# A change to a kernel

A Trainium2 kernel in raw Bass. Each change is traced through the code before it is run; then its result is given, and at the end why.

## The inputs

From the reference program:

~~~python
D_MODEL = 1024
BATCH = 1
SEQ = 256
DEPTH = 1
DEC_BATCH = 1
DEC_SEQ = 1024
PAST_LEN = 256
GRID_W = 64
NA_HEADS = 8
NA_HEAD_DIM = D_MODEL // 16
NA_WIDTH = NA_HEADS * NA_HEAD_DIM
NA_KH = 8
NA_KW = 16
POOL_WINDOWS = (2, 4, 8, 16)
POOL_GROUPS = 4
POOL_WIDTH = D_MODEL // 4
POOL_GROUP_DIM = POOL_WIDTH // POOL_GROUPS
CONV_WIDTH = D_MODEL // 4
CONV_K = 31
N_BRANCH = 3
N_IN = 3 * NA_WIDTH + POOL_WIDTH + 2 * CONV_WIDTH + N_BRANCH * D_MODEL
FFN_HIDDEN = ((8 * D_MODEL + 3 * 256 - 1) // (3 * 256)) * 256
N_MOD = 6
EPS = 1e-6
NEG_INF = -1e30
kernel_name = "hybrid_na_pool_conv_prefix_dit_step"
_drawn_inputs = setup_inputs
def setup_inputs(seed: int = 0) -> dict:
    key = jax.random.key(seed)
    ks = jax.random.split(key, 32)
    def nrm(k, shape, scale):
        return scale * jax.random.normal(k, shape, jnp.float32)
    D = D_MODEL
    kv_shape = (DEC_BATCH, DEPTH, PAST_LEN, NA_HEADS, NA_HEAD_DIM)
    return {
        "x_prompt": nrm(ks[0], (BATCH, SEQ, D), 1.0),
        "x_sample": nrm(ks[1], (DEC_BATCH, DEC_SEQ, D), 1.0),
        "cache_k": nrm(ks[2], kv_shape, 1.0),
        "cache_v": nrm(ks[3], kv_shape, 1.0),
        "c": nrm(ks[4], (DEC_BATCH, D), 1.0),
        "c_ctx": nrm(ks[5], (D,), 1.0),
        "w_mod": nrm(ks[6], (DEPTH, D, N_MOD * D), 0.5 * D ** -0.5),
        "b_mod": nrm(ks[7], (DEPTH, N_MOD * D), 0.02),
        "norm1_g": 1.0 + nrm(ks[8], (DEPTH, D), 0.05),
        "norm2_g": 1.0 + nrm(ks[9], (DEPTH, D), 0.05),
        "w_in": nrm(ks[10], (DEPTH, D, N_IN), D ** -0.5),
        "b_gate": nrm(ks[11], (DEPTH, N_BRANCH * D), 0.02),
        "rpb": nrm(ks[12], (DEPTH, NA_HEADS, 2 * NA_KH - 1, 2 * NA_KW - 1), 0.1),
        "w_oa": nrm(ks[13], (DEPTH, NA_WIDTH, D), NA_WIDTH ** -0.5),
        "w_pool": nrm(ks[14], (DEPTH, POOL_GROUPS, POOL_GROUP_DIM, POOL_GROUP_DIM), POOL_GROUP_DIM ** -0.5),
        "pool_scale": 1.0 + nrm(ks[15], (DEPTH, POOL_WIDTH), 0.05),
        "w_ob": nrm(ks[16], (DEPTH, POOL_WIDTH, D), POOL_WIDTH ** -0.5),
        "w_dw": nrm(ks[17], (DEPTH, CONV_K, CONV_WIDTH), CONV_K ** -0.5),
        "b_dw": nrm(ks[18], (DEPTH, CONV_WIDTH), 0.02),
        "conv_norm_g": 1.0 + nrm(ks[19], (DEPTH, CONV_WIDTH), 0.05),
        "conv_norm_b": nrm(ks[20], (DEPTH, CONV_WIDTH), 0.02),
        "w_oc": nrm(ks[21], (DEPTH, CONV_WIDTH, D), CONV_WIDTH ** -0.5),
        "w_out": nrm(ks[22], (DEPTH, D, D), D ** -0.5),
        "w_gu": nrm(ks[23], (DEPTH, D, 2 * FFN_HIDDEN), D ** -0.5),
        "w_down": nrm(ks[24], (DEPTH, FFN_HIDDEN, D), FFN_HIDDEN ** -0.5),
        "final_g": 1.0 + nrm(ks[25], (D,), 0.05),
    }
def setup_inputs(seed=0):
    import zlib
    import numpy as np
    out = dict(_drawn_inputs(seed))
    spreads = {}
    factors = {'cache_k': 6.071,
     'cache_v': 5.044,
     'norm2_g': 3.706,
     'b_gate': 8.0,
     'rpb': 64.0,
     'pool_scale': 7.856,
     'b_dw': 8.0,
     'conv_norm_g': 8.0,
     'conv_norm_b': 33.991}
    for name, (base, spread) in spreads.items():
        noise = np.random.default_rng([zlib.crc32(name.encode()), seed]).standard_normal(out[name].shape)
        drawn = base * np.exp(spread * noise) if base else spread * noise
        out[name] = __import__('jax').numpy.asarray(drawn.astype(out[name].dtype))
    for name, factor in factors.items():
        out[name] = (out[name] * factor).astype(out[name].dtype)
    return out
~~~

## The kernel

This version passes the check below. Parts that the changes do not touch are left out, as marked.

~~~python
import collections
from contextlib import ExitStack
import numpy as np
import concourse.bass as bass
from concourse import mybir
F32 = mybir.dt.float32
FR = mybir.dt.float32r
ACT = mybir.ActivationFunctionType
ALU = mybir.AluOpType
AX = mybir.AxisListType.X
P = 128
D = 1024
KD = D // P
LAT, CTX, PAST = 1024, 256, 256
T = LAT + CTX
NT = T // P
CHUNKS = ((0, 512), (512, LAT), (LAT, T))
HEADS, DH = 8, 64
NAW = HEADS * DH
KH, KW, GW = 8, 16, 64
ROWS = LAT // GW
# ... lines 22 to 24 left out
HID = 2816
BLOCKS = HID // (2 * P)
EPS = 1e-6
NEG = -1e30
N_IN = 3 * NAW + PW + 2 * CW + 3 * D
P_COL, A_COL, G_COL, GATE_COL = 3 * NAW, 3 * NAW + PW, 3 * NAW + PW + CW, 3 * NAW + PW + 2 * CW
OFF = {}
# ... lines 32 to 37 left out
CB = HALF + LAT + HALF + CTX + HALF
CV = LAT + HALF + CTX
CCTX = LAT + HALF
# ... lines 41 to 56 stand in the diff
    bm = g.cols[:, OFF["b_mod"] + a * KD:OFF["b_mod"] + b * KD]
    g.nc.vector.tensor_tensor(g.mod[:, a * KD:b * KD, :], source.rearrange("p (m j) -> p m j", j=2),
                              bm.rearrange("p (m j) -> p m j", j=1).broadcast_to([P, (b - a) * KD, 2]), ALU.add).then_inc(done, 1)
def mod_gain(g, n, gain, part, done):
    gv = g.cols[:, OFF[gain]:OFF[gain] + KD].rearrange("p (m j) -> p m j", j=1).broadcast_to([P, KD, 2])
    g.nc.vector.scalar_tensor_tensor(g.gain[:, n, :, :], g.mod[:, part * KD:(part + 1) * KD, :], 1.0, gv,
                                     ALU.add, ALU.mult).then_inc(done, 1)
class Pipe:
    def __init__(self, g, ctx):
        nc = g.nc
        sb = lambda name, shape, dt=F32: ctx.enter_context(nc.sbuf_tensor(name, shape, dt))
        sem = lambda name: ctx.enter_context(nc.semaphore(name))
        self.raw = sb("w_raw", [P, KD * P])
        self.hi = sb("w_hi", [P, 2, KD * P], FR)
        self.lo = sb("w_lo", [P, 2, KD * P], FR)
        self.raw_in, self.hi_ready, self.lo_ready = sem("w_raw_in"), sem("w_hi_ready"), sem("w_lo_ready")
PIECES = ((0, 0, 512, 0), (1, 0, 512, 512), (2, 0, CTX, LAT))
def padded(tok, lead, ctx_at):
    return lead + tok if tok < LAT else ctx_at
MIX_COLS = ([G_COL, A_COL, G_COL + P, A_COL + P, P_COL, P_COL + P]
            + [2 * NAW + i * P for i in range(4)] + [NAW + i * P for i in range(4)] + [i * P for i in range(4)])
MIX = len(MIX_COLS)
U_V, U_K, U_Q = 6, 10, 14
U_MEAN, U_VAR, U_POOL = 11, 12, 13
RING = 4
# ... lines 82 to 104 left out
    for part, (w, a) in enumerate(((wh, ah), (wh, al), (wl, ah))):
# ... lines 106 to 113 left out
def front_engines(g, W, held):
    nc = g.nc
    with ExitStack() as ctx:
        signals = []
        def sem(name):
            signals.append(held.enter_context(nc.semaphore(name)))
            return signals[-1]
        sb = lambda name, shape, dt=F32: ctx.enter_context(nc.sbuf_tensor(name, shape, dt))
# ... lines 122 to 126 left out
        late = sb("xT_then_mixers", [P, 2 * CV + 2 * PB + 2 * T + T + T])
        XT = late[:, 0:KD * T].rearrange("p (k t) -> p k t", k=KD)
        at = 0
# ... lines 130 to 133 left out
        conv, summed, evac = (v.rearrange("p (t n) -> p t n", t=2) for v in views[:3])
# ... lines 135 to 148 left out
        vt = sb("vt", [P, NT, P])
# ... lines 150 to 152 left out
        cached_kT = sb("cached_kT", [P, 4, PAST])
        wp = sb("wp", [P, 2, P])
        c_stack = nc.alloc_sbuf_tensor_at("silu_c_stack", [P, KD, P], FR, offset=aligned(nc.sbuf_base))
        mod_acc = sb("mod_acc", [P, 2, 2, 2 * P])
        normed = sb("normed0", [P, 3, CHUNKS[0][1]])
        tok = sb("tok_rstd0", [P, 2, NT])
# ... lines 159 to 165 left out
        ctx_turned, xt_ctx_ready, table_ready = sem("x_ctx_turned"), sem("xt_ctx_ready"), sem("sqrt_table_ready")
# ... lines 167 to 169 left out
        done, a_free, d_free = sem("mix_done"), sem("mix_free_act"), sem("mix_free_dve")
# ... lines 171 to 176 left out
        stored = (sem("evac_stored0"), sem("evac_stored1"))
        tok_stored, ck_stored, branch_stored = g.tok_stored, sem("ck_stored"), sem("mixer_branches_stored")
# ... lines 179 to 185 stand in the diff
        STEPS = 2 * KD
        modp = g.aux[:, 1, 0:2 * 3 * KD]
        banks = g.ps_all[:, 0:2, :]
        ctx_banks = (0, 1, 6, 7)
        RB = (g.ps_all[:, 2, :], g.ps_all[:, 3, :], g.ps_all[:, 5, 0:CTX])
        RB_TILES = ((0, 4), (4, 8), (8, 10))
        rows = g.ps_all[:, 4:8, :].rearrange("p b n -> p (b n)")
# ... lines 193 to 198 left out
        def after(n):
            return (d_free if by_vector(JOBS[n]) else a_free), freed(n)
# ... lines 201 to 203 left out
        def w_slot(u):
            if u == 2:
# ... lines 206 to 212 stand in the diff
            def load_w(u):
                if u:
                    sp.wait_ge(W.lo_ready, u)
                col = MIX_COLS[u] if u < MIX else GATE_COL + (u - MIX) * D
                sp.dma_start(W.raw[:, :].rearrange("p (k n) -> p k n", n=P), wv[:, :, col:col + P]).then_inc(W.raw_in, 48)
# ... lines 218 to 228 left out
            def load_inv(t):
                for half in range(2):
                    sp.dma_start(invs[t][half * 64:(half + 1) * 64, :],
                                 g.d["inv_count"][2 * t + half:2 * t + half + 1, :].broadcast_to([64, T])).then_inc(inv_in, 16)
            def store_rows(u):
                b = u % 2
                sp.wait_ge(a_free, copied(u))
                dst = g.d["qT"][u - U_Q, :, :] if u >= U_Q else g.d["kT"][u - U_K, :, 0:T]
                sp.dma_start(dst, evac[:, b, :]).then_inc(stored[b], 16)
            def store_tokens(u):
                sp.wait_ge(tok_ready, turns(u + 1))
                if u >= U_K:
                    col = (u - U_K) * P
# ... lines 242 to 251 stand in the diff
                if b <= LAT // P:
                    sp.dma_start(x_rows[:, a:b, :], g.d["x_sample"][a * P:b * P, :].rearrange("(t p) n -> p t n", p=P)).then_inc(x_in[n], 16)
# ... lines 254 to 516 left out
        def scalar(act):
            def split(u):
# ... lines 519 to 523 left out
                nc.scalar.activation(w_slot(u)[0], W.raw[:, :], ACT.Copy).then_inc(W.hi_ready, 1)
            def evacuate(u, c):
                n = JOB["unit", u, c]
                a, b = CHUNKS[c]
                ps = g.ps_all[:, n % RING, :]
                act.wait_ge(done, n + 1)
                if u in (0, 2):
                    if u == 2:
                        act.wait_ge(d_free, c + 1)
                    nc.scalar.activation(sig[:, a:b], ps[:, 0:b - a], ACT.Sigmoid).then_inc(a_free, 1)
                elif u in (4, 5):
                    for _, c0, w, tok in [p for p in PIECES if p[0] == c]:
                        at = padded(tok, 8, PCTX)
                        last = nc.scalar.activation(ppad[:, u - 4, at:at + w], ps[:, c0:c0 + w], ACT.Copy)
                    last.then_inc(a_free, 1)
                else:
                    if c == 0:
                        if u >= U_K + 2:
# ... lines 542 to 548 stand in the diff
                    if 0 not in parts:
                        return
                    act.wait_ge(turned, at + 1)
                    act.wait_ge(tok_stored, stored_tokens(u))
                    nc.scalar.activation(kt_ctx[:, :, :], flip[:, at % 2, 0:256].rearrange("p (t n) -> p t n", t=2), ACT.Copy).then_inc(tok_ready, 1)
                    return
                for part in parts:
                    a, b = V_PARTS[part]
                    act.wait_ge(turned, at + part + 1)
                    if part == 0 and u > U_V:
                        act.wait_ge(tok_stored, stored_tokens(u))
                    nc.scalar.activation(vt[:, a:b, :], flip[:, (at + part) % 2, 0:(b - a) * P].rearrange("p (t n) -> p t n", n=P), ACT.Copy).then_inc(tok_ready, 1)
            def cached_k_out():
                act.wait_ge(ck_turned, 1)
                for h in range(2):
                    nc.scalar.activation(cached_kT[:, 2 * h:2 * h + 2, :], flip[:, h, :].rearrange("p (a t) -> p a t", a=2), ACT.Copy).then_inc(ck_out, 1)
            def upper(n):
# ... lines 566 to 569 left out
                else:
# ... lines 571 to 574 left out
                    for p, q, j in token_pieces(a, b):
                        last = nc.scalar.activation(normed[:, n % 3, p - a:q - a], xn[:, f, p:q], ACT.Identity,
                                                    bias=g.mod[:, f, j:j + 1], scale=g.gain[:, 0, f, j:j + 1])
                    last.then_inc(act_scaled, 1)
                    act.wait_ge(act_scaled, n // 2 + 1)
                nc.scalar.activation(g.AH[:, f, a:b], normed[:, n % 3, 0:b - a], ACT.Copy).then_inc(ah_ready, 1)
# ... lines 581 to 587 left out
            def square_tile(t):
                src = x_rows[:, t, :] if t < LAT // P else x_ctx[:, t - LAT // P, :]
                if t:
                    act.wait_ge(sq_done, t)
                nc.scalar.activation(normed[:, :, :].rearrange("p b n -> p (b n)")[:, 0:D], src, ACT.Square,
                                     accum_out=tok[:, 0, t:t + 1]).then_inc(sq_done, 1)
# ... lines 594 to 650 left out
            for u in range(MIX):
# ... lines 652 to 676 left out
                if u == U_POOL:
                    for t in range(2):
                        for c in range(3):
# ... lines 680 to 682 left out
                            nc.scalar.activation(ppad[:, t, a:b], g.ps_all[:, n % RING, 0:b - a], ACT.Copy,
                                                 scale=g.cols[:, OFF["pool_scale"] + t:OFF["pool_scale"] + t + 1]).then_inc(a_free, 1)
                    split(u + 2)
                if u == 15:
                    for t in range(2):
                        act.wait_ge(ln_step, 1 + 2 * (t + 1))
                        for n, at in ((LAT, 0), (CTX, CCTX)):
                            x = conv[:, t, at:at + n]
                            nc.scalar.activation(x, x, ACT.Silu, bias=g.cols[:, OFF["cn_b"] + t:OFF["cn_b"] + t + 1],
                                                 scale=g.cols[:, OFF["cn_g"] + t:OFF["cn_g"] + t + 1]).then_inc(silu_ready, 1)
            act.wait_ge(mod_used, NG)
            nc.scalar.activation(g.mod[:, 2 * KD:5 * KD, :], modp.rearrange("p (m j) -> p m j", j=2), ACT.Copy).then_inc(mod_out, 1)
        def vector(dve):
# ... lines 696 to 834 left out
            both = mod_cols.rearrange("p (m s j) -> p m s j", s=2, j=2)
# ... lines 836 to 901 left out
            pool.wait_ge(sq_ready, 2)
            nc.gpsimd.tensor_tensor(sig[:, :], sig[:, :], square, ALU.add).then_inc(sq_summed, 1)
# ... lines 904 to 923 stand in the diff
BESIDE = 21
TURN, TIMES = 2, 3
STEPS = HEADS * QT
STEPS_END = STEPS + TIMES
# ... lines 928 to 936 left out
class Gates:
    def __init__(self, g, ctx, W):
        sem = lambda name: ctx.enter_context(g.nc.semaphore(name))
# ... lines 940 to 942 left out
        self.rows = g.nc.dram_tensor("gates", (GATES, P, T), F32, kind="Internal").ap()
def attention_engines(g, G, sem, front):
# ... lines 945 to 947 left out
    with ExitStack() as ctx:
# ... lines 949 to 972 stand in the diff
        scored, max_step, max_ready, past_ready, local_ready, sum_step, sum_ready, normal = (
            sem("scored"), sem("max_step"), sem("max_ready"), sem("past_exp_ready"), sem("local_exp_ready"), sem("sum_step"), sem("sum_ready"), sem("normalised"))
        t_done, p_hi, p_lo = (sem("t_done0"), sem("t_done1")), (sem("p_hi0"), sem("p_hi1")), (sem("p_lo0"), sem("p_lo1"))
        times_v, summed_v, olo_ready, out_ready, out_stored = (sem("times_v"), sem("summed_v"), sem("olo_ready"),
                                                               sem("out_ready"), sem("out_stored"))
# ... lines 978 to 993 stand in the diff
        wv = g.d["w_in"].rearrange("(k p) n -> p k n", p=P)
        def sync(sp):
            def load_w(u):
                sp.wait_ge(W.lo_ready, MIX + u)
                col = GATE_COL + (u % 3) * D + (u // 3) * P
                sp.dma_start(W.raw[:, :].rearrange("p (k n) -> p k n", n=P), wv[:, :, col:col + P]).then_inc(W.raw_in, 48)
            def load_k(h):
                if h:
                    sp.wait_ge(v_lo, h)
                for half in range(2):
                    sp.dma_start(kq_src[half * 64:half * 64 + 64, :], k_rows[h * 64:h * 64 + 64, :]).then_inc(k_in, 16)
            def load_q(h):
                sp.wait_ge(k_lo, h + 1)
# ... lines 1007 to 1025 stand in the diff
                u, c = q // 3, q % 3
# ... lines 1027 to 1039 stand in the diff
            load_b(0, 0)
            store_gate(1)
            load_q(0)
            store_gate(2)
            load_b(0, 1)
            store_gate(3)
            load_v(0)
            for s in range(STEPS_END + 1):
# ... lines 1048 to 1051 left out
                    load_w(3)
                h, n = s // QT, s % QT
# ... lines 1054 to 1074 stand in the diff
            def gate_piece(x):
                q, k = x // KD, x % KD
# ... lines 1077 to 1089 left out
            def scores(s):
                b, n = s // QT % 2, s % QT
                if n == 0:
# ... lines 1093 to 1107 stand in the diff
                for m, K in enumerate((KA, KB)):
                    mm = nc.tensor.matmul(psS_past, q, K[:, b, k0:k0 + PAST], start=(m == 0), stop=(m == 1))
                mm.then_inc(scored, 1)
            def turn(s):
                pe.wait_ge(normal, s + 1)
                for bank, bl in enumerate(blocks(s % QT)):
                    if bl:
                        pe.wait_ge(p_lo[bank], b0(s) if bank == 0 else s)
                        for j, _ in bl:
                            mm = nc.tensor.transpose(psT[:, turned_at(j):turned_at(j) + P], prob[:, s % 3, j * P:(j + 1) * P], g.ident[:, :])
                        mm.then_inc(t_done[bank], 1)
            def value(s):
                b, n = s // QT % 2, s % QT
                if n == 0:
                    pe.wait_ge(v_lo, s // QT + 1)
                if n < NL:
                    pe.wait_ge(p_lo[0], b0(s) + 1)
                pe.wait_ge(p_lo[1], s + 1)
                if s >= 2:
                    pe.wait_ge(summed_v, s - 1)
                both = sum(blocks(n), [])
                for m, (j, v) in enumerate(both):
                    mm = nc.tensor.matmul(psV[s % 2][:, 0:2 * P], VV[:, b, v, :], PT[:, s % 2, j, :], start=(m == 0), stop=(m == len(both) - 1))
# ... lines 1131 to 1133 left out
            for s in range(STEPS_END):
# ... lines 1135 to 1143 left out
                if 0 <= s - TIMES < STEPS:
                    value(s - TIMES)
        def scalar(act):
            def split(u):
# ... lines 1148 to 1150 left out
                nc.scalar.activation(W.hi[:, u % 2, :], W.raw[:, :], ACT.Copy).then_inc(W.hi_ready, 1)
            def prepare(what, h):
                b = h % 2
                if what == "k":
                    act.wait_ge(k_in, h * 32 + 32)
# ... lines 1156 to 1165 stand in the diff
                n = CHUNKS[c][1] - CHUNKS[c][0]
                act.wait_ge(g_done, q + 1)
                if q >= 2:
                    act.wait_ge(g_stored[q % 2], 16 * (q // 2))
                col = OFF["b_gate"] + (u % 3) * KD + u // 3
                nc.scalar.activation(staged[:, q % 2, 0:n], psG[:, q % 2, 0:n], ACT.Identity, bias=g.cols[:, col:col + 1]).then_inc(g_free, 1)
            def exponential(s):
                plan = tile_plan(s % QT)
                act.wait_ge(max_ready, s + 1)
                c = st[:, s % 4, :]
# ... lines 1176 to 1182 stand in the diff
                for bank, bl in enumerate(blocks(s % QT)):
                    if bl:
# ... lines 1185 to 1196 stand in the diff
                gate_out(q)
            prepare("k", 0)
# ... lines 1199 to 1201 left out
            nc.scalar.activation(st[:, 3, 3:4], g.eps[:, 0:1], ACT.Exp).then_inc(table_loaded, 1)
            for s in range(STEPS_END + 1):
                h, n = s // QT, s % QT
# ... lines 1205 to 1218 left out
                if h + 1 < HEADS:
                    if n == (2 if h else 3):
                        prepare("k", h + 1)
                    elif n == 5:
# ... lines 1223 to 1242 stand in the diff
                dve.wait_ge(scored, s + 1)
                if s >= 3:
                    dve.wait_ge(t_done[1], s - 2)
                c = st[:, s % 4, :]
# ... lines 1247 to 1257 stand in the diff
            def total(s):
                c = st[:, s % 4, :]
                if not tile_plan(s % QT):
                    dve.wait_ge(past_ready, s + 1)
                else:
                    dve.wait_ge(local_ready, b0(s) + 1)
                    nc.vector.tensor_tensor(c[:, 4:5], c[:, 3:4], c[:, 4:5], ALU.add).then_inc(sum_step, 1)
                    dve.wait_ge(sum_step, b0(s) + 1)
                nc.vector.reciprocal(c[:, 5:6], c[:, 4:5]).then_inc(sum_ready, 1)
            def lower(s):
                for bank, bl in enumerate(blocks(s % QT)):
                    if bl:
                        dve.wait_ge(p_hi[bank], (b0(s) if bank == 0 else s) + 1)
                        j0, j1 = bl[0][0], bl[-1][0] + 1
                        nc.vector.tensor_tensor(PT[:, s % 2, j0:j1, P:2 * P], psT[:, turned_at(j0):turned_at(j0) + (j1 - j0) * P].rearrange("p (j n) -> p j n", n=P),
                                                PT[:, s % 2, j0:j1, 0:P].bitcast(F32), ALU.subtract).then_inc(p_lo[bank], 1)
# ... lines 1274 to 1293 stand in the diff
                h, n = s // QT, s % QT
                if s < STEPS:
# ... lines 1296 to 1298 left out
                if 0 <= s - TIMES - 1 < STEPS:
                    gather(s - TIMES - 1)
                if 0 <= s - TURN < STEPS:
# ... lines 1302 to 1312 stand in the diff
                nc.gpsimd.tensor_tensor(W.lo[:, u % 2, :], W.raw[:, :], W.hi[:, u % 2, :].bitcast(F32), ALU.subtract).then_inc(W.lo_ready, 1)
            def prepare(what, h):
                b = h % 2
                if what == "k":
                    pool.wait_ge(k_hi, h + 1)
                    nc.gpsimd.tensor_tensor(KB[:, b, :], kq_src[:, :], KA[:, b, :].bitcast(F32), ALU.subtract).then_inc(k_lo, 1)
# ... lines 1319 to 1345 stand in the diff
                    normalise(s - 1)
                if s == 1:
                    prepare("v", 0)
                if s == QT:
                    clear(g, front.signals)
# ... lines 1351 to 1376 stand in the diff
UNITS_WO = GATES + KD
UNITS_FFN = UNITS_WO + KD
HTILES = HID // P
PROJ = (("w_oc", 0, (6, 7), 2), ("w_ob", 2, (4, 5), 1), ("w_oa", 4, (0, 1, 2, 3), 0))
# ... lines 1381 to 1384 left out
FFN_AT = {unit: UNITS_FFN + n for n, unit in enumerate(FFN)}
# ... lines 1386 to 1399 left out
REAR_AT = {job: n for n, job in enumerate(REAR)}
# ... lines 1401 to 1445 left out
READ = {"P2": 0, "P6": 4, "P5": 8, "P3": 12}
# ... lines 1447 to 1455 left out
def rear_counts():
    seen, counts = collections.Counter(), []
# ... lines 1458 to 1478 left out
def rear_engines(g, G, sem, attention):
    nc = g.nc
    W, g_stored = G.W, G.stored
    with ExitStack() as ctx:
        R0 = g.operands_end + 4 * (KD * P) * 5
        at = lambda name, shape, offset, dt=F32: nc.alloc_sbuf_tensor_at(name, shape, dt, offset=R0 + offset)
        ROW = 4 * KD * T
        BH = at("BH", [P, KD, T], 0, FR)
        BL = at("BL", [P, KD, T], ROW, FR)
        rows = at("branch_and_gates", [P, 3, 3 * WIDE], 2 * ROW)
# ... lines 1489 to 1529 left out
        done, a_free, d_free, s_free = sem("rear_done"), sem("rear_free_act"), sem("rear_free_dve"), sem("rear_free_stat")
        rb_free = sem("rear_free_rstd")
        b_in, b_hi, b_lo = [sem(f"branch_in{b}") for b in range(3)], sem("branch_hi"), sem("branch_lo")
# ... lines 1533 to 2496 left out
        def vector(dve):
# ... lines 2498 to 2744 left out
            def last_scale(t):
                dve.wait_ge(last_step, 2)
                dve.wait_ge(y_gained, 4)
                for half in range(2):
                    part = y_out[t % 5][:, half * 512:(half + 1) * 512]
# ... lines 2750 to 2887 left out
def phase_middle(g):
    nc = g.nc
    g.operands_end = nc.sbuf_base
    with ExitStack() as ctx:
# ... lines 2892 to 2898 stand in the diff
            attention = attention_engines(g, G, sem, front)
        rear = rear_engines(g, G, sem, attention)
# ... lines 2901 to 2930 left out
def build(nc, arrays, phases=9, scratch_kind="Internal"):
# ... lines 2932 to 2938 left out
    with ExitStack() as ctx:
        sb = lambda name, shape, dt=F32: ctx.enter_context(nc.sbuf_tensor(name, shape, dt))
# ... lines 2941 to 2949 left out
        g.ps_all = ctx.enter_context(nc.psum_tensor("ps_all", [P, 8, 512], F32))
        g.ps = g.ps_all[:, 0:6, :].rearrange("p (s c) n -> p s c n", s=2)
# ... lines 2952 to 2957 left out
def lay_out(i):
    both = np.stack([columns(i["c"][0]), columns(i["c_ctx"])], axis=2).reshape(P, 2 * KD)
# ... lines 2960 to 2962 left out
    rpb = np.zeros((HEADS, 2 * KH - 1, 2 * GW - 1), np.float32)
# ... lines 2964 to 2967 left out
    row = np.arange(P)[:, None] // GW
    seen = (np.arange(WIN)[None] >= row) & (np.arange(WIN)[None] < row + KH)
    inv = []
    for w in (2, 4, 8, 16):
        row = []
# ... lines 2973 to 2976 left out
    a = {
        "cols": np.ascontiguousarray(np.concatenate(packed, axis=1)),
        "ident": np.eye(P, dtype=np.float32),
        "col_mask": np.tile(np.where(inside, 0.0, NEG), (2, 1)).astype(np.float32),
# ... lines 2981 to 2999 left out
~~~

## The check

Each version is built for the chip and then run in the instruction-level simulator with its race detector on. The run must end, and the outputs must be finite and agree with the reference within bounds. A version can fail by a data race, a semaphore race, a deadlock, NaN or inf, wrong values, a read of memory that it has not written, or a refusal by the build. The simulator fills memory that was never written with NaN and refuses most reads of bytes that still belong to an earlier tile.

## Change 1, to the kernel above

~~~diff
--- before.py
+++ after.py
@@ -41,16 +41,11 @@
 PB = 8 + LAT + 16 + CTX + 8
 PCTX = 8 + LAT + 16
 WIN = 10
-TROWS, TCOLS = 8, 16
-WROWS, WCOLS = 12, 32
-COL0 = (0, 8, 24, 32)
-KIND = (0, 1, 1, 2)
-KINDS = 3
-SPAN = WCOLS + TCOLS
-WINDOWS = len(COL0) * ROWS * WCOLS // P
-V_CTX, V_PAST = WINDOWS, WINDOWS + CTX // P
+TCOLS = 8
+STRIPES = GW // TCOLS
+REACH = 3 * TCOLS
+V_CTX, V_PAST = STRIPES, STRIPES + CTX // P
 V_BLOCKS = V_PAST + PAST // P
-V_STORES = 16 * (2 * len(COL0) + 2)
 class Ctx:
     pass
 def mod_bias(g, a, b, source, done):
@@ -179,7 +174,6 @@
         mod_in = (sem("late_wmod_in0"), sem("late_wmod_in1"))
         acc_step, mod_used, mod_out, mod_step = sem("mod_acc_step"), sem("mod_acc_used"), sem("late_mod_out"), sem("late_mod_step")
         wv = g.d["w_in"].rearrange("(k p) n -> p k n", p=P)
-        v_windows = g.v_windows.rearrange("(w t e c) n -> w e c t n", w=len(COL0), t=LAT // P, e=2)
         wmv = g.d["w_mod"].rearrange("(k p) n -> p k n", p=P)
         NG = 3 * D // (2 * P)
         MOD0 = 2 * D
@@ -206,7 +200,7 @@
                 return w2_hi[:, :], w2_lo[:, :]
             return W.hi[:, u % 2, :], W.lo[:, u % 2, :]
         def stored_tokens(u):
-            return V_STORES * min(u - U_V, U_K - U_V) + 32 * max(u - U_K, 0)
+            return 32 * (u - U_V)
         def turns(u):
             return 0 if u < U_V else 3 * (u - U_V) if u <= U_K else 12 + min(u - U_K, 4)
         def sync(sp):
@@ -242,10 +236,7 @@
                     sp.dma_start(g.d["new_k"][:, col:col + P].rearrange("(t p) n -> p t n", p=P), kt_ctx[:, :, :]).then_inc(tok_stored, 32)
                     return
                 col = (u - U_V) * P
-                for n, kc in enumerate(COL0):
-                    for parity in range(2):
-                        sp.dma_start(v_windows[n, parity, :, :, col:col + P], vt[parity * GW + kc:parity * GW + kc + WCOLS, 0:LAT // P, :]).then_inc(tok_stored, 16)
-                sp.dma_start(g.d["v"][LAT:T, col:col + P].rearrange("(t p) n -> p t n", p=P), vt[:, 8:10, :]).then_inc(tok_stored, 16)
+                sp.dma_start(g.d["v"][:, col:col + P].rearrange("(t p) n -> p t n", p=P), vt[:, :, :]).then_inc(tok_stored, 16)
                 sp.dma_start(g.d["new_v"][:, col:col + P].rearrange("(t p) n -> p t n", p=P), vt[:, 8:10, :]).then_inc(tok_stored, 16)
             def load_rows(n):
                 a, b = X_GROUPS[n]
@@ -542,7 +533,11 @@
                             act.wait_ge(stored[u % 2], 16 * ((u - U_K) // 2))
                         if U_V + 2 <= u < U_Q + 2:
                             act.wait_ge(turned, turns(u - 1))
-                    nc.scalar.activation(evac[:, u % 2, a:b], ps[:, 0:b - a], ACT.Copy).then_inc(a_free, 1)
+                    if c < 2:
+                        out = evac[:, u % 2, 0:LAT].rearrange("p (s r c) -> p s r c", s=STRIPES, c=TCOLS)[:, :, a // GW:b // GW, :]
+                        nc.scalar.activation(out, ps.rearrange("p (r s c) -> p s r c", s=STRIPES, c=TCOLS), ACT.Copy).then_inc(a_free, 1)
+                    else:
+                        nc.scalar.activation(evac[:, u % 2, a:b], ps[:, 0:b - a], ACT.Copy).then_inc(a_free, 1)
             def token_major(u, parts):
                 at = turns(u)
                 if u >= U_K:
@@ -904,20 +899,21 @@
         return Engines(sync, tensor, scalar, vector, gpsimd, ((mod_step, 2), (branch_stored, 16 * 6)), after, signals)
 V_PARTS = ((0, 4), (4, 8), (8, 10))
 QT = NT
-LOCAL = WROWS * WCOLS
+LOCAL = ROWS * REACH
 PCOLS = LOCAL + PAST
-HALVES = ((0, LAT // 2), (LAT // 2, T))
-HALF_TILES = (4, QT)
+PARTS = ((0, LAT // 2), (LAT // 2, LAT), (LAT, T))
+PART_TILES = (STRIPES, STRIPES, QT)
 def tile_plan(n):
-    return divmod(n, len(COL0)) if n < LAT // P else None
+    return [s for s in (n - 1, n, n + 1) if 0 <= s < STRIPES] if n < STRIPES else None
+def local_at(n):
+    return LOCAL - P * len(tile_plan(n))
 def window_start(row):
     return min(max(row - KH // 2, 0), ROWS - KH)
 def blocks(n):
     plan = tile_plan(n)
     if plan is None:
         return [], [(3, V_CTX), (4, V_CTX + 1)]
-    half, group = plan
-    return [(j, len(COL0) * group + half + j) for j in range(3)], [(3, V_PAST), (4, V_PAST + 1)]
+    return [(3 - len(plan) + j, s) for j, s in enumerate(plan)], [(3, V_PAST), (4, V_PAST + 1)]
 def turned_at(j):
     return j * P if j < 3 else 512 + (j - 3) * P
 GATES = 3 * KD
@@ -949,24 +945,24 @@
         sb = lambda name, shape, dt=F32: ctx.enter_context(nc.sbuf_tensor(name, shape, dt))
         KW_ = T + PAST
         kq_src = sb("kq_src", [P, KW_])
-        bias_src = sb("bias_src", [P, 2, WROWS, SPAN])
+        bias_src = sb("bias_src", [P, ROWS, REACH])
         QS = sb("QS", [P, 2, T], FR)
         KA = sb("KA", [P, 2, KW_], FR)
         KB = sb("KB", [P, 2, KW_], FR)
         VV = sb("VV", [P, 2, V_BLOCKS, 2 * DH], FR)
-        bias = sb("bias", [P, 2, KINDS, LOCAL])
-        col_mask = sb("col_mask", [P, KINDS, WCOLS])
+        bias = sb("bias", [P, 2, 2, LOCAL])
+        col_mask = sb("col_mask", [P, 2, REACH])
         prob = sb("prob", [P, 3, PCOLS])
         PT = sb("PT", [P, 2, 5, 2 * P], FR)
-        OT = sb("OT", [P, T])
-        OLO = sb("OLO", [64, HALVES[1][1] - HALVES[1][0]])
+        OT = sb("OT", [P, 2, T])
+        OLO = sb("OLO", [64, LAT // 2])
         st = sb("softmax_cols", [P, 4, 6])
         psG = g.ps_all[:, 0:2, :]
         psS_local, psS_past = g.ps_all[:, 3, 0:LOCAL], g.ps_all[:, 4, 0:PAST]
         psT = g.ps_all[:, 5:7, :].rearrange("p b n -> p (b n)")
         psV = (g.ps_all[:, 2, :], g.ps_all[:, 7, :])
         q_in, k_in, v_in, mask_in = sem("q_in"), sem("k_in"), sem("v_in"), sem("mask_in")
-        b_in, b_cleared = (sem("b_in0"), sem("b_in1")), sem("b_cleared")
+        b_in, b_cleared = sem("b_in"), sem("b_cleared")
         v_src = kq_src[:, 0:V_BLOCKS * DH].rearrange("p (t n) -> p t n", n=DH)
         q_hi, q_lo, k_hi, k_lo, v_hi, v_lo = sem("q_hi"), sem("q_lo"), sem("k_hi"), sem("k_lo"), sem("v_hi"), sem("v_lo")
         table_ready, table_loaded = sem("bias_ready"), sem("exp_table_loaded")
@@ -978,16 +974,12 @@
         NL = LAT // P
         def b0(s):
             return (s // QT) * NL + min(s % QT, NL)
-        def tables_ready(h, half):
-            return table_ready, KINDS * (2 * h + half + 1)
+        def tables_ready(h):
+            return table_ready, 2 * (h + 1)
         def chunks_ending(s):
             return [q for q in range(3 * BESIDE) if chunk_step(q) == s]
         def units_freed(s):
             return [q // 3 for q in chunks_ending(s) if q % 3 == 2]
-        def by_tiles(tiles, tokens):
-            return [(tiles[:, n * 2 * P:(n + 1) * 2 * P].rearrange("p (r c) -> p r c", c=TCOLS),
-                     tokens[:, 0:LAT].rearrange("p (r c) -> p r c", c=GW)[:, :, n * TCOLS:(n + 1) * TCOLS]) for n in range(len(COL0))] + [
-                        (tiles[:, LAT:T], tokens[:, LAT:T])]
         q_rows = g.d["qT"].rearrange("a p t -> (a p) t")
         k_rows = g.d["kT"].rearrange("a p t -> (a p) t")
         out_rows = g.d["branch"].rearrange("a p t -> (a p) t")
@@ -1007,19 +999,18 @@
                 for half in range(2):
                     sp.dma_start(kq_src[half * 64:half * 64 + 64, 0:T], q_rows[h * 64:h * 64 + 64, :]).then_inc(q_in, 16)
             def load_b(h, half):
-                if h:
-                    sp.wait_ge(*tables_ready(h - 1, half))
-                else:
-                    sp.wait_ge(b_cleared, half + 1)
-                for r in range(TROWS):
-                    row = TROWS * half + r
+                if half == 0:
+                    if h:
+                        sp.wait_ge(*tables_ready(h - 1))
+                    else:
+                        sp.wait_ge(b_cleared, 1)
+                for row in range(half * ROWS // 2, (half + 1) * ROWS // 2):
                     first = window_start(row)
-                    at = first - half * KH // 2
-                    sp.dma_start(bias_src[r * TCOLS:(r + 1) * TCOLS, half, at:at + KH, :], rpb_rows(g, h, first - row + KH - 1)).then_inc(b_in[half], 16)
+                    sp.dma_start(bias_src[row * TCOLS:(row + 1) * TCOLS, first:first + KH, :], rpb_rows(g, h, first - row + KH - 1)).then_inc(b_in, 16)
             def load_v(h):
                 sp.wait_ge(q_lo, h + 1)
                 col = slice(h * DH, (h + 1) * DH)
-                for at, src in ((0, g.v_windows), (V_CTX, g.d["v"][LAT:T, :]), (V_PAST, g.d["cache_v"])):
+                for at, src in ((0, g.d["v"]), (V_PAST, g.d["cache_v"])):
                     part = src[:, col].rearrange("(t p) n -> p t n", p=P)
                     sp.dma_start(v_src[:, at:at + part.shape[1], :], part).then_inc(v_in, 16)
             def store_gate(q):
@@ -1027,13 +1018,12 @@
                 a, b = CHUNKS[c]
                 sp.wait_ge(g_free, q + 1)
                 sp.dma_start(G.rows[u, :, a:b], staged[:, q % 2, 0:b - a]).then_inc(g_stored[q % 2], 16)
-            def store_out(h, half):
-                sp.wait_ge(out_ready, 2 * h + half + 1)
-                a, b = HALVES[half]
-                sp.dma_start(out_rows[h * 64:h * 64 + 64, a:b], OT[0:64, a:b]).then_inc(out_stored, 16)
+            def store_out(h, part):
+                sp.wait_ge(out_ready, 3 * h + part + 1)
+                a, b = PARTS[part]
+                sp.dma_start(out_rows[h * 64:h * 64 + 64, a:b], OT[0:64, h % 2, a:b]).then_inc(out_stored, 16)
             sp.wait_ge(*front.ends[0])
-            for group, kind in ((0, 0), (1, 1), (3, 2)):
-                sp.dma_start(col_mask[:, kind, :], mask_rows(g, group)).then_inc(mask_in, 16)
+            sp.dma_start(col_mask[:, 0, :], mask_rows(g)).then_inc(mask_in, 16)
             load_k(0)
             load_w(2)
             store_gate(0)
@@ -1054,21 +1044,20 @@
                 if h + 1 < HEADS:
                     if s == 1 or (n == 0 and h):
                         load_k(h + 1)
-                    if n in (1, 4):
-                        load_b(h + 1, n // 4)
+                    if n in (1, 2):
+                        load_b(h + 1, n - 1)
                     elif n == 3:
                         load_q(h + 1)
                     elif n == 6:
                         load_v(h + 1)
-                if n == 9 and h < HEADS:
-                    store_out(h, 0)
-                if n == TIMES + 1 and h > 0:
-                    store_out(h - 1, 1)
+                if h > 0 and n in (3, 4, 5):
+                    store_out(h - 1, n - 3)
                 for u in units_freed(s - 3):
                     if 0 < u <= BESIDE - 2:
                         load_w(u + 3)
-            store_out(HEADS - 1, 1)
-            sp.wait_ge(out_stored, 16 * 2 * HEADS)
+            for part in (1, 2):
+                store_out(HEADS - 1, part)
+            sp.wait_ge(out_stored, 16 * len(PARTS) * HEADS)
             for b in range(2):
                 sp.wait_ge(g_stored[b], 16 * ((3 * BESIDE + 1 - b) // 2))
         def tensor(pe):
@@ -1093,15 +1082,12 @@
                     pe.wait_ge(q_lo, s // QT + 1)
                     pe.wait_ge(k_lo, s // QT + 1)
                 plan = tile_plan(n)
-                at = 2 * plan[1] + plan[0] if plan else n
-                q = QS[:, b, at * P:(at + 1) * P]
+                q = QS[:, b, n * P:(n + 1) * P]
                 if plan:
-                    r0, c0 = plan[0] * KH // 2, COL0[plan[1]]
                     if s:
                         pe.wait_ge(max_step, 2 * b0(s))
                     for m, K in enumerate((KA, KB)):
-                        keys = K[:, b, 0:LAT].rearrange("p (r c) -> p r c", c=GW)[:, r0:r0 + WROWS, c0:c0 + WCOLS]
-                        nc.tensor.matmul(psS_local.rearrange("p (i j) -> p i j", j=WCOLS), q, keys, start=(m == 0), stop=(m == 1))
+                        nc.tensor.matmul(psS_local[:, local_at(n):LOCAL], q, K[:, b, plan[0] * P:(plan[-1] + 1) * P], start=(m == 0), stop=(m == 1))
                 k0 = T if plan else LAT
                 if s:
                     pe.wait_ge(past_ready, s)
@@ -1156,10 +1142,9 @@
                     nc.scalar.activation(KA[:, b, :], kq_src[:, :], ACT.Copy).then_inc(k_hi, 1)
                 elif what == "q":
                     act.wait_ge(q_in, h * 32 + 32)
-                    for out, src in by_tiles(QS[:, b, :], kq_src):
-                        nc.scalar.activation(out, src, ACT.Copy, scale=DH ** -0.5).then_inc(q_hi, 1)
+                    nc.scalar.activation(QS[:, b, :], kq_src[:, 0:T], ACT.Copy, scale=DH ** -0.5).then_inc(q_hi, 1)
                 elif what == "v":
-                    act.wait_ge(v_in, h * 48 + 48)
+                    act.wait_ge(v_in, h * 32 + 32)
                     nc.scalar.activation(VV[:, b, :, 0:DH], v_src, ACT.Copy).then_inc(v_hi, 1)
             def gate_out(q):
                 u, c = q // 3, q % 3
@@ -1176,7 +1161,8 @@
                 pr = prob[:, s % 3, :]
                 nc.scalar.activation(pr[:, LOCAL:PCOLS], psS_past, ACT.Exp, bias=c[:, 2:3], accum_out=c[:, 4:5]).then_inc(past_ready, 1)
                 if plan:
-                    nc.scalar.activation(pr[:, 0:LOCAL], pr[:, 0:LOCAL], ACT.Exp, bias=c[:, 2:3], accum_out=c[:, 3:4]).then_inc(local_ready, 1)
+                    a = local_at(s % QT)
+                    nc.scalar.activation(pr[:, a:LOCAL], pr[:, a:LOCAL], ACT.Exp, bias=c[:, 2:3], accum_out=c[:, 3:4]).then_inc(local_ready, 1)
             def upper(s):
                 if s >= 2:
                     act.wait_ge(times_v, s - 1)
@@ -1185,12 +1171,12 @@
                         act.wait_ge(t_done[bank], (b0(s) if bank == 0 else s) + 1)
                         j0, j1 = bl[0][0], bl[-1][0] + 1
                         nc.scalar.activation(PT[:, s % 2, j0:j1, 0:P], psT[:, turned_at(j0):turned_at(j0) + (j1 - j0) * P].rearrange("p (j n) -> p j n", n=P), ACT.Copy).then_inc(p_hi[bank], 1)
-            def lower_rows(h, half):
-                act.wait_ge(summed_v, h * QT + HALF_TILES[half])
-                if 2 * h + half:
-                    act.wait_ge(out_ready, 2 * h + half)
-                a, b = HALVES[half]
-                nc.scalar.activation(OLO[:, 0:b - a], OT[64:P, a:b], ACT.Copy).then_inc(olo_ready, 1)
+            def lower_rows(h, part):
+                act.wait_ge(summed_v, h * QT + PART_TILES[part])
+                if 3 * h + part:
+                    act.wait_ge(out_ready, 3 * h + part)
+                a, b = PARTS[part]
+                nc.scalar.activation(OLO[:, 0:b - a], OT[64:P, h % 2, a:b], ACT.Copy).then_inc(olo_ready, 1)
             split(1)
             act.wait_ge(*front.ends[1])
             for q in range(2):
@@ -1223,20 +1209,16 @@
                         prepare("q", h + 1)
                     elif n == 8:
                         prepare("v", h + 1)
-                if n == 9 and h < HEADS:
-                    lower_rows(h, 0)
-                if n == TIMES + 1 and h > 0:
-                    lower_rows(h - 1, 1)
-            lower_rows(HEADS - 1, 1)
+                if h > 0 and n in (2, 3, 4):
+                    lower_rows(h - 1, n - 2)
+            lower_rows(HEADS - 1, 2)
         def vector(dve):
             def prepare(h):
                 b = h % 2
                 r = 64 if b == 0 else 0
-                parts = by_tiles(QS[r:r + 64, b, :], kq_src[r:r + 64, :])
-                for n, (part, src) in enumerate(parts):
-                    dve.wait_ge(q_hi, h * len(parts) + n + 1)
-                    op = nc.vector.scalar_tensor_tensor(part, src, DH ** -0.5, part.bitcast(F32), ALU.mult, ALU.subtract)
-                op.then_inc(q_lo, 1)
+                part = QS[r:r + 64, b, :]
+                dve.wait_ge(q_hi, h + 1)
+                nc.vector.scalar_tensor_tensor(part, kq_src[r:r + 64, 0:T], DH ** -0.5, part.bitcast(F32), ALU.mult, ALU.subtract).then_inc(q_lo, 1)
             def maximum(s):
                 b, n = s // QT % 2, s % QT
                 plan = tile_plan(n)
@@ -1247,11 +1229,12 @@
                 if not plan:
                     nc.vector.tensor_reduce(c[:, 2:3], psS_past, AX, ALU.max, negate=True).then_inc(max_ready, 1)
                     return
-                half, group = plan
-                if group == 0:
-                    dve.wait_ge(*tables_ready(s // QT, half))
+                h, a = s // QT, local_at(n)
+                if n == 0:
+                    dve.wait_ge(*tables_ready(h))
+                seen = bias[:, b, 1, P:LOCAL] if n == 0 else bias[:, b, 1, 0:2 * P] if n == STRIPES - 1 else bias[:, b, 0, :]
                 nc.vector.tensor_reduce(c[:, 1:2], psS_past, AX, ALU.max).then_inc(max_step, 1)
-                nc.vector.tensor_tensor_reduce(prob[:, s % 3, 0:LOCAL], psS_local, bias[:, half, KIND[group], :],
+                nc.vector.tensor_tensor_reduce(prob[:, s % 3, a:LOCAL], psS_local[:, a:LOCAL], seen,
                                                1.0, -3.0e38, ALU.add, ALU.max, c[:, 0:1]).then_inc(max_step, 1)
                 dve.wait_ge(max_step, 2 * (b0(s) + 1))
                 nc.vector.tensor_scalar(c[:, 2:3], c[:, 0:1], c[:, 1:2], -1.0, ALU.max, ALU.mult).then_inc(max_ready, 1)
@@ -1274,20 +1257,18 @@
             def gather(s):
                 h, n = s // QT, s % QT
                 dve.wait_ge(times_v, s + 1)
-                if h and n in (0, HALF_TILES[0]):
-                    dve.wait_ge(out_stored, 16 * (2 * (h - 1) + (n > 0) + 1))
-                plan = tile_plan(n)
-                if plan:
-                    half, group = plan
-                    out = OT[:, half * LAT // 2:(half + 1) * LAT // 2].rearrange("p (r w c) -> p w r c", r=TROWS, c=TCOLS)[:, group, :, :]
+                if h > 1 and n == 0:
+                    dve.wait_ge(out_stored, 16 * len(PARTS) * (h - 1))
+                if tile_plan(n):
+                    out = OT[:, h % 2, 0:LAT].rearrange("p (r w c) -> p w r c", r=ROWS, c=TCOLS)[:, n, :, :]
                     both = psV[s % 2][:, 0:2 * P].rearrange("p (a r c) -> p r c a", a=2, c=TCOLS)
                 else:
-                    out, both = OT[:, n * P:(n + 1) * P], psV[s % 2][:, 0:2 * P].rearrange("p (a q) -> p q a", a=2)
+                    out, both = OT[:, h % 2, n * P:(n + 1) * P], psV[s % 2][:, 0:2 * P].rearrange("p (a q) -> p q a", a=2)
                 nc.vector.tensor_reduce(out, both, AX, ALU.add).then_inc(summed_v, 1)
-            def add_rows(h, half):
-                a, b = HALVES[half]
-                rows = OT[0:64, a:b]
-                dve.wait_ge(olo_ready, 2 * h + half + 1)
+            def add_rows(h, part):
+                a, b = PARTS[part]
+                rows = OT[0:64, h % 2, a:b]
+                dve.wait_ge(olo_ready, 3 * h + part + 1)
                 nc.vector.tensor_tensor(rows, rows, OLO[:, 0:b - a], ALU.add).then_inc(out_ready, 1)
             prepare(0)
             for s in range(STEPS_END + 1):
@@ -1302,11 +1283,9 @@
                     lower(s - TURN)
                 if n == 5 and h + 1 < HEADS:
                     prepare(h + 1)
-                if n == 9 and h < HEADS:
-                    add_rows(h, 0)
-                if n == TIMES + 1 and h > 0:
-                    add_rows(h - 1, 1)
-            add_rows(HEADS - 1, 1)
+                if h > 0 and n in (2, 3, 4):
+                    add_rows(h - 1, n - 2)
+            add_rows(HEADS - 1, 2)
         def gpsimd(pool):
             def lower(u):
                 pool.wait_ge(W.hi_ready, MIX + u + 1)
@@ -1319,27 +1298,28 @@
                 elif what == "v":
                     pool.wait_ge(v_hi, h + 1)
                     nc.gpsimd.tensor_tensor(VV[:, b, :, DH:2 * DH], v_src, VV[:, b, :, 0:DH].bitcast(F32), ALU.subtract).then_inc(v_lo, 1)
-            def tables(h, half):
-                pool.wait_ge(b_in[half], 16 * TROWS * (h + 1))
-                if h:
-                    pool.wait_ge(max_step, 2 * (b0((h - 1) * QT + 4 * half + 3) + 1))
-                for kind in range(KINDS):
-                    seen = bias_src[:, half, :, TCOLS // 2 * kind:TCOLS // 2 * kind + WCOLS]
-                    nc.gpsimd.tensor_tensor(bias[:, half, kind, :].rearrange("p (i j) -> p i j", j=WCOLS), seen[:, :, ::-1],
-                                            col_mask[:, kind, :].rearrange("p (a j) -> p a j", a=1).broadcast_to([P, WROWS, WCOLS]), ALU.add).then_inc(table_ready, 1)
+            def tables(h):
+                b = h % 2
+                pool.wait_ge(b_in, 16 * ROWS * (h + 1))
+                if h >= 2:
+                    pool.wait_ge(max_step, 2 * (h - 1) * NL)
+                seen = bias_src[:, :, ::-1].rearrange("p r (s c) -> p s r c", c=TCOLS)
+                for kind in range(2):
+                    mask = col_mask[:, kind, :].rearrange("p (s a c) -> p s a c", a=1, c=TCOLS).broadcast_to([P, 3, ROWS, TCOLS])
+                    nc.gpsimd.tensor_tensor(bias[:, b, kind, :].rearrange("p (s r c) -> p s r c", r=ROWS, c=TCOLS), seen, mask, ALU.add).then_inc(table_ready, 1)
             def normalise(s):
-                a = 0 if tile_plan(s % QT) else LOCAL
+                a = local_at(s % QT) if tile_plan(s % QT) else LOCAL
                 pool.wait_ge(sum_ready, s + 1)
                 c, pr = st[:, s % 4, :], prob[:, s % 3, :]
                 nc.gpsimd.tensor_scalar(pr[:, a:PCOLS], pr[:, a:PCOLS], c[:, 5:6], 1.0, ALU.mult, ALU.mult).then_inc(normal, 1)
             lower(1)
-            pool.wait_ge(mask_in, 16 * KINDS)
-            for half in range(2):
-                nc.gpsimd.memset(bias_src[:, half, :, :], NEG).then_inc(b_cleared, 1)
+            nc.gpsimd.memset(bias_src[:, :, :], NEG).then_inc(b_cleared, 1)
+            nc.gpsimd.memset(col_mask[:, 1, :], 0.0).then_inc(b_cleared, 1)
             prepare("k", 0)
-            tables(0, 0)
             lower(2)
-            tables(0, 1)
+            pool.wait_ge(mask_in, 16)
+            pool.wait_ge(b_cleared, 2)
+            tables(0)
             for s in range(STEPS_END):
                 h, n = s // QT, s % QT
                 if 0 <= s - 1 < STEPS:
@@ -1351,26 +1331,24 @@
                 for u in units_freed(s - 1):
                     if 0 < u <= BESIDE - 2:
                         lower(u + 2)
-                if n == 1 and 0 < h < HEADS:
-                    tables(h, 1)
                 if h + 1 < HEADS:
                     if n == (2 if h else 3):
                         prepare("k", h + 1)
-                    elif n == 4:
-                        tables(h + 1, 0)
+                    elif n == 6:
+                        tables(h + 1)
                     elif n == 8:
                         prepare("v", h + 1)
         return Engines(sync, tensor, scalar, vector, gpsimd,
                        [(g_free, 3 * BESIDE), (g_free, 3 * BESIDE - 1), (summed_v, STEPS)] + [(max_step, 2 * HEADS * NL), (past_ready, STEPS)]
                        + [(p_lo[0], HEADS * NL), (p_lo[1], STEPS), (summed_v, STEPS)])
-def mask_rows(g, group):
+def mask_rows(g):
     mask = g.d["col_mask"]
-    return bass.AP(tensor=mask.tensor, offset=mask.offset + group * TCOLS * GW + COL0[group], ap=[[0, TROWS], [GW, TCOLS], [1, WCOLS]])
+    return bass.AP(tensor=mask.tensor, offset=mask.offset + TCOLS * GW, ap=[[0, ROWS], [GW, TCOLS], [1, REACH]])
 def rpb_rows(g, h, first):
     rpb = g.d["rpb"]
     rows, width = 2 * KH - 1, 2 * GW - 1
-    return bass.AP(tensor=rpb.tensor, offset=rpb.offset + (h * rows + first) * width + WCOLS,
-                   ap=[[1, TCOLS], [width, KH], [1, SPAN]])
+    return bass.AP(tensor=rpb.tensor, offset=rpb.offset + (h * rows + first) * width + GW - KW,
+                   ap=[[1, TCOLS], [width, KH], [1, REACH]])
 RCH = ((0, 512), (512, LAT), (LAT, T))
 FIRST_PASS, SECOND_PASS = (0, 2), (1,)
 WIDE = 512
@@ -2892,7 +2870,6 @@
         sem = lambda name: ctx.enter_context(nc.semaphore(name))
         W = Pipe(g, ctx)
         g.tok_stored = sem("tok_stored")
-        g.v_windows = nc.dram_tensor("v_windows", (WINDOWS * P, NAW), F32, kind="Internal").ap()
         with ExitStack() as held:
             front = front_engines(g, W, held)
             G = Gates(g, ctx, W)
~~~

### Trace

1. The diff in order.
- Constants: 8-column stripes; `STRIPES`=8, `REACH`=24, `V_CTX`=8, `V_PAST`=10, `V_BLOCKS`=12.
- Front: `v_windows` goes; `stored_tokens` is 32 per unit; V is stored whole into `g.d["v"]`; `evacuate` permutes chunks 0 and 1 of `evac` to (s r c).
- Plan: `LOCAL`=384, three `PARTS`, `tile_plan`, `local_at`, `blocks`.
- Attention buffers: `bias_src`, `bias`, `col_mask`, a two-slot `OT`, `OLO` of 512, one `b_in`.
- Sync: `load_b`, `load_v`, `store_out` in three parts, at n=3,4,5 of the next head.
- Tensor, scalar, vector: contiguous q and keys, `lower_rows`/`add_rows` at n=2,3,4, a `gather` wait on `out_stored`.
- Pool: `tables(h)` once per head; the memsets now precede the `mask_in` wait. `mask_rows` and `rpb_rows` get new offsets.

2. Evacuation. `ps` is [P,512], viewed (r s c) with r=8, so input and output are both [P,8,8,8], three free dims. Chunk 0 fills rows 0..7 of every stripe, chunk 1 rows 8..15. At c==0 the slot is guarded by `turned >= turns(u-1)` and `stored[u%2]`; for u=12 these are 13 and 16, which cover unit 10. Does turning tiles 0..3 now need both chunks? It does, and the PE wait in front of those turns is in left-out lines, so it stays undecided.

3. V counts. Two DMAs of 16 make 32 per V unit and one increment of 32 per K unit, so `32 * (u - U_V)` is right for both. `load_v` issues two DMAs, and the scalar engine waits `h * 32 + 32`. `v` has ten tiles and the cache two, which fills the 12 blocks and 768 of 1536 columns of `kq_src`.

4. Geometry. Interior query column 8n+c sees keys from 8n+c-8 to 8n+c+7, inside stripes n-1..n+1. Stripe 0 sees columns 0..15 and stripe 7 sees 48..63, all unmasked, which matches mask kind 1 set to 0.0. The old index into a padded rpb row was 63+(q-k). The new one is 48+c+(23-j)=71+c-j, and q-k is 8+c-j, so they agree. Mask rows start at query column 8 and key column 0, the interior pattern. Values agree.

5. Edge tiles. n=0: `local_at`=128, keys 0..255, bias `P:LOCAL`, blocks (1,0),(2,1). n=7: keys 768..1023, bias `0:2*P`, blocks (1,6),(2,7). n=3: a=0 and three stripes. Exp, normalise and the turns all start at the same column, so prob columns 0..127 of an edge tile are never read. `seen` has steps -8, 24, -1 over 3x16x8, three free dims, as have the mask and the output.

6. Tables. `load_b(h+1)` at n=1,2 waits `table_ready >= 2(h+1)`. `tables(h+1)` at n=6 waits 256(h+2) of `b_in`, everything issued so far, an exact count. Its WAR wait at argument h, `2 * (h - 1) * NL`, covers head h-2, the last reader of slot h%2. Unwindowed rows keep NEG from the memset. `b_cleared >= 1` is met by the first of two in-order memsets, and `pool.wait_ge(b_cleared, 2)` covers reads by pool.

7. Moved wait. Formerly `mask_in` stood before the `bias_src` memset and carried sync's `front.ends[0]` to pool. Now pool has only `W.hi_ready >= MIX+2` from `lower(1)`, and scalar's `split(1)` runs before its wait on `front.ends[1]`. Can `bias_src` lie over front bytes that a store still reads? The front context has released its memory, so reuse is possible; the first front allocations and the final sync waits are left out. This is an open exposure, not an established race.

8. Output schedule. Gather of step s runs in vector iteration s+4. Part 0 of head h-1 needs `summed_v >= 10(h-1)+8`, reached in iteration 10h+1, before n=2. Part 2 needs 10h, reached at 10h+3, before n=4. At the tail, s=82,83 do parts 0 and 1 of head 7, and part 2 follows the loop. Sync stores part 0 at s=83 and the rest after. The final wait is 16·3·8=384. No cycle appears in the printed waits.

9. `OT` reuse. `if h > 1 and n == 0: dve.wait_ge(out_stored, 16 * len(PARTS) * (h - 1))`. For h=2 this sits in vector iteration s=24 and waits for 48, meant as the three stores of head 0 leaving slot 0. Which stores can have been issued by then? Head 0's go out at sync s=13,14,15. Head 1's part 0 goes out at sync s=23, once `out_ready >= 4`, which `add_rows(1, 0)` gives at vector s=22. Part 1 needs 5, given at vector s=23. Both can be in flight before the wait at s=24.

10. Does anything finish head 0's part 2 before head 1's part 0 is issued? Sync never waits on `out_stored` before the loop ends, and vector's first such wait is this one. Scalar's `lower_rows` waits `summed_v` and `out_ready`, not stores. The Trainium skill's DMA page says that DMA completion is not FIFO per issuing engine, and that two DMAs in flight on one semaphore can fill each other's count. So, as far as these waits go, 48 might be made of 32 from head 0, part of its last store and increments from head 1's part 0. `gather(20)` could then overwrite `OT[:, 0, ...]` while the context part of head 0 is still being read.

11. The old waits as a comparison. For h≥1, n=0 at iteration 10h+4, gather came before `add_rows(h-1, 1)` in that same iteration, so no store beyond the awaited one could exist. At n=4, in iteration 10h+8, the next half's `add_rows` came at n=9. Both counts were exact. Moving `add_rows` to n=2,3 removes that, while `stored` and `g_stored` keep one semaphore per slot.

12. Space. `bias_src`, `bias`, `VV` and `OLO` shrink by 768+768+2048+256 floats, and `OT` grows by 1280. The total falls.

13. Weighing. Layout, values and tables close. The exposure in step 7 would be met earlier but rests on unseen addresses. Step 10 likely follows from printed lines on every schedule's structure: from head 2, the wait on `out_stored` might be met by increments of different stores. The forecast is a semaphore race there.

Verdict before the run: it fails with a semaphore race (chance of passing: 27 in 100).

### Result

The version failed with a data race.

~~~text
RaceCondition: Single-core race (core 0)
WRITE(bias_src) without proper synchronization with prior op READ(xT_then_mixers) that updates mixer_branches_stored to 96, but this WRITE only waited on mixer_branches_stored >= 32. The prior op is SDMA packets on HWDGE queue of SP (qSPDynamicHW) engines 0,1,2,3,4,5,6,7,8,9,10,11,12,13,14,15 (#83 on engine 0).
Prior Instruction I-284 :  SP DMACopy wait:S[ln_silu]>=4 out=[dt.float32@branch_dram_set+1147904:[[1280, 128], [1, 256]]] in=[dt.float32@xT_then_mixers_set+2334:[[10334, 128], [1, 256]]] queue=qSPDynamicHW mode=Copy oob_is_err=True cce_op=AluOpType.bypass single_packet=False ant_dge_precooked=True  update:S[mixer_branches_stored]+=16
Current Instruction I-21067 :  PL Memset out=[dt.float32@bias_src_set:[[384, 128], [1, 384]]] mode=Const constant=4048155338  update:S[b_cleared]++1
~~~

## Trying a fix

Step 7 left this open: pool's `bias_src` memset holds `mixer_branches_stored` >= 32, while the store reading `xT_then_mixers` completes at 96. `mask_in` must precede the memset again, and `front.ends[1]` names 96 directly. Step 10's suspected `out_stored` mixing is also guarded against, by a wait between heads in `store_out`.

~~~diff
--- before.py
+++ after.py
@@ -1021,4 +1021,6 @@
             def store_out(h, part):
                 sp.wait_ge(out_ready, 3 * h + part + 1)
+                if h and part == 0:
+                    sp.wait_ge(out_stored, 16 * len(PARTS) * h)
                 a, b = PARTS[part]
                 sp.dma_start(out_rows[h * 64:h * 64 + 64, a:b], OT[0:64, h % 2, a:b]).then_inc(out_stored, 16)
@@ -1314,9 +1316,10 @@
                 nc.gpsimd.tensor_scalar(pr[:, a:PCOLS], pr[:, a:PCOLS], c[:, 5:6], 1.0, ALU.mult, ALU.mult).then_inc(normal, 1)
             lower(1)
+            pool.wait_ge(*front.ends[1])
+            pool.wait_ge(mask_in, 16)
             nc.gpsimd.memset(bias_src[:, :, :], NEG).then_inc(b_cleared, 1)
             nc.gpsimd.memset(col_mask[:, 1, :], 0.0).then_inc(b_cleared, 1)
             prepare("k", 0)
             lower(2)
-            pool.wait_ge(mask_in, 16)
             pool.wait_ge(b_cleared, 2)
             tables(0)
~~~

Pool waits for all 96 increments and for the mask load before it clears anything, and sync reaches that load without help from the memset. Every store of a head now follows the full count of the head before, so the gather's count cannot be mixed. Neither wait closes a cycle. What remains is the unseen wait before the turns of step 2, and `col_mask` at a new address, which sync writes early. Chance of passing: 70 in 100.

The patched version passed the check.

The run confirms that the race is gone; it was not run on a chip. The patch cures the race. `front.ends[1]` alone gives the 96 that the message asks for. The try's "`mask_in` must precede the memset again" is not shown: whether other front work under `bias_src` needs `mask_in` is unproven, and that wait may be more order than needed. The `out_stored` hunk is unproven too: no run reported that fault. The change's layout and schedule stay.

## Why change 1 failed

The rule is about reused memory: a compute engine may write bytes that a DMA issued by SP reads only once a wait shows that the reads are over. The Trainium skill's DMA page names the completion semaphore as the ordering a kernel author has. Before the change, `pool.wait_ge(mask_in, 16 * KINDS)` stood above the memset, and SP issues the mask DMA behind its own front work. By what path that wait carried the end of the branch stores rests partly on left-out lines. Without such a wait, on a chip the memset could put `NEG` into the stored branch.

The trace in hindsight. Step 7 found the place but closed it as "an open exposure, not an established race". It assumed that unseen addresses or waits might save the memset. The printed code weighed against that: `(branch_stored, 16 * 6)` is among the front's ends, SP and Scalar each wait on an end before their first writes into reused memory, and Pool had no such wait once `mask_in` moved. The overlap itself and parts of the front code were unprinted.

Step 13 then put a later suspicion first, although it granted that step 7's would be met earlier, and spoke of "every schedule's structure" for something that it had not shown.

The counts of step 9 hold, but the overwrite that step 10 names does not: `gather(20)` has n=0 and writes only columns of `OT[:, 0, 0:LAT]`, while the context part is `LAT:T`, first rewritten by `gather(28)`. Of the bytes that head 0's stores read, `gather(20)` overwrites only bytes of part 0 and 1. At vector s=24, when the wait for 48 stands, head 1's store, issued at sync s=23, may be in flight. The patched version makes SP wait for head 0's full count before that store, so its increments come after those that the wait counts.

To carry over. When a wait moves below a first write into memory reused from an earlier phase, ask which finished work that wait carried indirectly to the writing engine, and whether any remaining wait carries the old phase's last DMA reads.
